# A change to a kernel

A Trainium2 kernel in Tile. Each change is traced through the code before it is run; then its result is given, and at the end why.

## The inputs

From the reference program:

~~~python
D_MODEL = 1024
BATCH = 1
SEQ = 128
DEPTH = 2
DEC_BATCH = 1
DEC_SEQ = 512
PAST_LEN = 128
GRID_W = 64
N_HEADS = 8
N_KV_HEADS = 2
HEAD_DIM = 64
Q_W = N_HEADS * HEAD_DIM
KV_W = N_KV_HEADS * HEAD_DIM
AXIS_DIM = HEAD_DIM // 2
ROPE_THETA = 10000.0
Q_BLOCK = 128
CONV_W = 512
CONV_K = 31
POOL_W = 512
POOL_GROUPS = 4
POOL_GC = POOL_W // POOL_GROUPS
POOL_WINDOWS = (2, 4, 8, 16)
SGU_W = 512
SGU_GROUPS = 4
SGU_GC = SGU_W // SGU_GROUPS
SGU_CHUNK = 128
BRANCH_W = 512
N_BRANCH = 4
D_FF = 4 * D_MODEL
IN_W = Q_W + 2 * KV_W + 2 * CONV_W + POOL_W + 2 * SGU_W
EPS = 1e-6
kernel_name = "hybrid_diffusion_prefix_trunk_step"
_drawn_inputs = setup_inputs
def setup_inputs(seed: int = 0) -> dict:
    key = jax.random.key(seed)
    ks = jax.random.split(key, 32)
    f32 = jnp.float32
    def nrm(k, shape, scale):
        return jax.random.normal(k, shape, f32) * scale
    D = D_MODEL
    return {
        'x_prompt': nrm(ks[0], (BATCH, SEQ, D), 1.0),
        'x_sample': nrm(ks[1], (DEC_BATCH, DEC_SEQ, D), 1.0),
        'cache_k': nrm(ks[2], (DEC_BATCH, DEPTH, PAST_LEN, N_KV_HEADS, HEAD_DIM), 1.0),
        'cache_v': nrm(ks[3], (DEC_BATCH, DEPTH, PAST_LEN, N_KV_HEADS, HEAD_DIM), 1.0),
        'c': nrm(ks[4], (DEC_BATCH, D), 1.0),
        'c_ctx': nrm(ks[5], (D,), 1.0),
        'w_mod': nrm(ks[6], (DEPTH, D, 6 * D), 0.5 * D ** -0.5),
        'b_mod': nrm(ks[7], (DEPTH, 6 * D), 0.01),
        'norm1_g': 1.0 + nrm(ks[8], (DEPTH, D), 0.05),
        'w_in': nrm(ks[9], (DEPTH, D, IN_W), D ** -0.5),
        'q_norm_g': 1.0 + nrm(ks[10], (DEPTH, HEAD_DIM), 0.05),
        'k_norm_g': 1.0 + nrm(ks[11], (DEPTH, HEAD_DIM), 0.05),
        'conv_w': nrm(ks[12], (DEPTH, CONV_K, CONV_W), CONV_K ** -0.5),
        'conv_b': nrm(ks[13], (DEPTH, CONV_W), 0.01),
        'conv_ln_g': 1.0 + nrm(ks[14], (DEPTH, CONV_W), 0.05),
        'conv_ln_b': nrm(ks[15], (DEPTH, CONV_W), 0.01),
        'pool_w': nrm(ks[16], (DEPTH, POOL_GROUPS, POOL_GC, POOL_GC), POOL_GC ** -0.5),
        'pool_scale': 1.0 + nrm(ks[17], (DEPTH, POOL_W), 0.05),
        'sgu_norm_g': 1.0 + nrm(ks[18], (DEPTH, SGU_W), 0.05),
        'sgu_w': nrm(ks[19], (DEPTH, SGU_GROUPS, SGU_CHUNK, SGU_CHUNK), SGU_CHUNK ** -0.5),
        'sgu_b': 1.0 + nrm(ks[20], (DEPTH, SGU_GROUPS, SGU_CHUNK), 0.01),
        'w_branch': nrm(ks[21], (DEPTH, N_BRANCH, BRANCH_W, D), BRANCH_W ** -0.5),
        'w_gate': nrm(ks[22], (DEPTH, D, N_BRANCH * D), D ** -0.5),
        'b_gate': nrm(ks[23], (DEPTH, N_BRANCH * D), 0.01),
        'w_out': nrm(ks[24], (DEPTH, D, D), D ** -0.5),
        'norm2_g': 1.0 + nrm(ks[25], (DEPTH, D), 0.05),
        'w_mlp_in': nrm(ks[26], (DEPTH, D, D_FF), D ** -0.5),
        'w_mlp_out': nrm(ks[27], (DEPTH, D_FF, D), D_FF ** -0.5),
        'final_norm_g': 1.0 + nrm(ks[28], (D,), 0.05),
    }
def setup_inputs(seed=0):
    import zlib
    import numpy as np
    out = dict(_drawn_inputs(seed))
    spreads = {}
    factors = {'cache_k': 8.0,
     'cache_v': 8.0,
     'q_norm_g': 8.0,
     'conv_b': 8.0,
     'conv_ln_g': 7.008,
     'conv_ln_b': 8.0,
     'pool_scale': 5.563,
     'sgu_norm_g': 7.077,
     'sgu_b': 8.0,
     'b_gate': 8.0}
    for name, (base, spread) in spreads.items():
        noise = np.random.default_rng([zlib.crc32(name.encode()), seed]).standard_normal(out[name].shape)
        drawn = base * np.exp(spread * noise) if base else spread * noise
        out[name] = __import__('jax').numpy.asarray(drawn.astype(out[name].dtype))
    for name, factor in factors.items():
        out[name] = (out[name] * factor).astype(out[name].dtype)
    return out
~~~

## The kernel

This version passes the check below.

~~~python
from contextlib import ExitStack, contextmanager
import numpy as np
import concourse.bass as bass
import concourse.tile as tile
from concourse import mybir
from concourse._compat import with_exitstack
F32 = mybir.dt.float32
F32R = mybir.dt.float32r
AF = mybir.ActivationFunctionType
ALU = mybir.AluOpType
AX = mybir.AxisListType
P = 128
D = 1024
KC = D // P
DEPTH = 2
SEQ = 128
LAT = 512
T = SEQ + LAT
TH = T // 2
PAST = 128
NH, NKV, HD = 8, 2, 64
HE = HD // 2
CONV_W, CONV_K = 512, 31
PADC = CONV_K // 2
CB = PADC + SEQ + PADC + LAT + PADC
CO = SEQ + PADC + LAT
NG = 4
WINDOWS = (2, 4, 8, 16)
PP = 8
PB = PP + SEQ + PP + LAT + PP
DFF = 4096
EPS = 1e-6
GRID_W = 64
CONV_LATER = 6000
DMA_AHEAD = 4
FILL = 1.4
TCARGS = dict(schedule_with_timeline_sim=True)
SEGS = ((0, SEQ, 1), (SEQ, T, 0))
HALVES = ((0, TH), (TH, T))
P0 = 512 - TH
BR_ORDER = (0, 3, 2, 1)
def _order():
    r = [("q", i) for i in range(4)] + [("k", 0), ("v", 0)] + [("a", i) for i in range(8)]
    gate = lambda b: [("g", b, m) for m in range(8)]
    branch = lambda b: [("b", b, m) for m in range(4)]
    r += gate(0) + [("sv", i) for i in range(4)] + branch(0) + [("u", i) for i in range(4)]
    r += gate(3) + [("p", i) for i in range(4)] + branch(3)
    r += gate(2) + branch(2) + gate(1) + branch(1)
    r += [("o", m) for m in range(8)] + [("i", 0, j) for j in range(8)]
    for b in range(4):
        if b < 3:
            r += [("i", b + 1, j) for j in range(8)]
        r += [("f", b, m) for m in range(8)]
    return r
ORDER = _order()
NS = len(ORDER)
C_BMOD, C_N1, C_N2, C_BG = 0, 48, 56, 64
C_CW, C_CB, C_LG, C_LB, C_PS = 96, 220, 224, 228, 232
C_QE, C_QO, C_KG, C_KS, C_FG = 236, 237, 238, 239, 240
NC = 248
def _f(x):
    return x.bitcast(F32)
def _run(g):
    try:
        while True:
            next(g)
    except StopIteration as e:
        return e.value
def _weave(main, other, ratio):
    live, due = [main, other], 0.0
    while live:
        due += ratio
        while main in live and (due >= 1 or other not in live):
            due -= 1
            if next(main, StopIteration) is StopIteration:
                live.remove(main)
        if other in live and next(other, StopIteration) is StopIteration:
            live.remove(other)
@with_exitstack
def trunk(ctx, tc, a, o):
    nc = tc.nc
    vec, act, pool, pe, sp = nc.vector, nc.scalar, nc.gpsimd, nc.tensor, nc.sync
    uid = [0]
    def nm(s):
        uid[0] += 1
        return f"{s}{uid[0]}"
    def opened(name):
        return tc.tile_pool(name=name, bufs=1, reuse_waits="tile")
    cst = ctx.enter_context(tc.tile_pool(name="cst", bufs=1))
    wp = ctx.enter_context(tc.tile_pool(name="wp", bufs=1))
    hp = ctx.enter_context(tc.tile_pool(name="hp", bufs=1))
    sm = ctx.enter_context(tc.tile_pool(name="sm", bufs=1))
    ctx.enter_context(tc.manual_schedule(engines={mybir.EngineType.PE, mybir.EngineType.SP}))
    def maker(p, tag, bufs, width):
        def mk(n=width, dt=F32, base=tag):
            return p.tile([P, n], dt, tag=tag, bufs=bufs, padded_shape=[P, width], name=nm(base))
        return mk
    hslot = maker(hp, "h", 16, T)
    gx = maker(hp, "gx", 8, T)
    tmp = maker(hp, "tmp", 6, CB)
    acc = []
    @contextmanager
    def banks(**bufs):
        with tc.tile_pool(name=nm("acc"), bufs=1, space=bass.MemoryType.PSUM, reuse_waits="tile") as p:
            acc.append((p, bufs))
            yield
            acc.pop()
    def psum(tag):
        p, bufs = acc[-1]
        return p.tile([P, 512 if tag in ("pt", "po") else 1024], F32, tag=tag, bufs=bufs[tag], name=nm(tag))
    def small(n, dt=F32, bufs=16):
        return sm.tile([P, n], dt, tag=f"sm{n}", bufs=bufs, name=nm("sm"))
    def const(n, name, dt=F32):
        return cst.tile([P, n], dt, tag=name, name=name)
    @contextmanager
    def later(n):
        save = tc.cur_priority
        tc.cur_priority = save + n
        yield
        tc.cur_priority = save
    ident, ones_d, ones_c, ones_q, ones_k = (const(P, n) for n in ("ident", "ones_d", "ones_c", "ones_q", "ones_k"))
    pfix = const(NG * 32, "pfix")
    epsc = const(4, "epsc")
    cvec = const(2 * KC, "cvec")
    silu = const(KC * 32, "silu")
    modc = [const(96, f"mod{l}") for l in range(DEPTH)]
    lcol = [const(NC, f"cols{l}") for l in range(DEPTH)]
    bgh = const(32, "bgh")
    cw = const(4 * CONV_K, "cw")
    sp.dma_start(out=cvec, in_=a["cvec"])
    x = [gx(base="x") for _ in range(KC)]
    for c in range(KC):
        pool.dma_start(out=x[c], in_=a["x"][c])
    for l in range(DEPTH):
        pool.dma_start(out=lcol[l], in_=a["cols"][l])
    for t, n in ((ident, "ident"), (ones_q, "ones_q"), (ones_k, "ones_k"), (pfix, "pfix")):
        pool.dma_start(out=t, in_=a[n])
    for n, e in enumerate((EPS, HD * EPS)):
        vec.memset(epsc[:, n:n + 1], e)
    eps1, eps_q = (epsc[:, n:n + 1] for n in range(2))
    vec.memset(ones_d, 1.0 / D)
    vec.memset(ones_c, 1.0 / CONV_W)
    vec.memset(silu, 0.0)
    sv3 = silu.rearrange("p (k m) -> p k m", m=32)
    th, t2 = small(2 * KC), small(2 * KC)
    act.activation(th, cvec, AF.Tanh, scale=0.5)
    vec.scalar_tensor_tensor(t2, th, 1.0, cvec, ALU.add, ALU.mult)
    vec.tensor_scalar(sv3[:, :, 0:2], t2.rearrange("p (k s) -> p k s", s=2), 0.5, None, ALU.mult)
    qd = [tc.dram_tile([NH, 4, HE, T], F32, name=f"qd{l}") for l in range(DEPTH)]
    kd = [tc.dram_tile([2, P, T], F32, name=f"kd{l}") for l in range(DEPTH)]
    xd = tc.dram_tile([KC, P, T], F32, name="xd")
    order = [(l, s) for l in range(DEPTH) for s in range(NS)]
    nxt = {"dma": 0, "split": 0, "use": 0}
    raws, ready = {}, {}
    split_on = [vec]
    def raw_tile():
        return wp.tile([P, 1024], F32, tag="raw", bufs=3, name=nm("raw"))
    def split(src, mk, n, eng=None, mkl=None):
        h, lo = mk(n, F32R, "h"), (mkl or mk)(n, F32R, "l")
        act.activation(h, src, AF.Copy)
        (eng or vec).tensor_tensor(lo, src, _f(h), ALU.subtract)
        return h, lo
    wh_, wl_ = maker(wp, "wh", 3, 1024), maker(wp, "wl", 3, 1024)
    def advance(i):
        last = len(order) - 1
        while nxt["dma"] <= min(i + DMA_AHEAD, last):
            l, s = order[nxt["dma"]]
            r = raw_tile()
            sp.dma_start(out=r, in_=a["slabs"][l, s])
            raws[nxt["dma"]] = r
            nxt["dma"] += 1
        while nxt["split"] <= min(i + 2, last):
            n = nxt["split"]
            ready[n] = split(raws.pop(n), wh_, 1024, split_on[0], wl_)
            nxt["split"] += 1
    def use(*key):
        i = nxt["use"]
        assert ORDER[order[i][1]] == key, (key, ORDER[order[i][1]])
        nxt["use"] += 1
        advance(i)
        return tuple(w.rearrange("p (k c) -> p k c", c=P) for w in ready.pop(i))
    def step(v, w, kk, xk, first, last):
        (wh, wl), (xh, xl) = w, xk
        for pi, (w_, x_) in enumerate(((wh, xh), (wh, xl), (wl, xh))):
            for c0, c1 in HALVES:
                pe.matmul(v[:, c0:c1], w_[:, kk, :], x_[:, c0:c1], start=first and pi == 0, stop=last and pi == 2)
    def mtile(w, acts, k0=0):
        v = psum("ps")[:, P0:P0 + T]
        for k, xk in enumerate(acts):
            step(v, w, k0 + k, xk, k == 0, k == len(acts) - 1)
            yield
        return v
    def mtiles(keys, acts):
        vs = [psum(t)[:, P0:P0 + T] for t in ("ps", "ps", "sc")]
        ws = [use(*key) for key in keys]
        for k, xk in enumerate(acts):
            for v, w in zip(vs, ws):
                step(v, w, k, xk, k == 0, k == len(acts) - 1)
            yield
        return vs
    def mm3(dst, w, xk, first, last):
        (wh, wl), (xh, xl) = w, xk
        pe.matmul(dst, wh, xh, start=first, stop=False)
        pe.matmul(dst, wh, xl, start=False, stop=False)
        pe.matmul(dst, wl, xh, start=False, stop=last)
    def rstd_from(v, n, eps_t, eps, mk):
        r, u = mk(n, F32, "r"), mk(n, F32, "u")
        act.activation(r, v, AF.Abs_reciprocal_sqrt, bias=eps_t)
        vec.scalar_tensor_tensor(u, r, -0.5, r, ALU.mult, ALU.mult)
        vec.scalar_tensor_tensor(u, v, eps, u, ALU.add, ALU.mult)
        vec.scalar_tensor_tensor(r, u, 1.5, r, ALU.add, ALU.mult)
        return r
    def colsum(ones, src, n=T):
        hn = (n + 1) // 2
        v = psum("sc")[:, 512 - hn:512 - hn + n]
        for c0, c1 in ((0, hn), (hn, n)):
            pe.matmul(v[:, c0:c1], ones, src[:, c0:c1], start=True, stop=True)
        return v
    def sumsq(acc, xk, n, mk):
        q = mk(n, F32, "sq")
        act.activation(q, xk, AF.Square)
        if acc is None:
            return q
        vec.tensor_tensor(acc, acc, q, ALU.add)
        return acc
    def mod3(l, v):
        return modc[l].rearrange("p (v c s) -> p v c s", v=6, s=2)[:, v]
    def mod_steps(l, g):
        loads = [(k, j) for k in range(KC) for j in range(2)]
        got = {}
        def fetch(n):
            if n < len(loads):
                k, j = loads[n]
                got[n] = raw_tile()
                sp.dma_start(out=got[n], in_=a["w_mod"][l, k * P:(k + 1) * P, (2 * g + j) * D:(2 * g + j + 1) * D])
        fetch(0)
        yield
        t = psum("pt")
        for n, (k, j) in enumerate(loads):
            fetch(n + 1)
            r = got.pop(n)
            for hh in range(2):
                q = 2 * j + hh
                pe.matmul(t[32 * q:32 * q + 32], sv3[:, k, :], r[:, hh * 512:(hh + 1) * 512], start=k == 0, stop=k == KC - 1)
            yield
        rows = tmp(512)
        act.activation(rows, t, AF.Copy)
        yield
        tr = psum("pt")
        for nb in range(4):
            pe.transpose(tr[:, nb * P:(nb + 1) * P], rows[:, nb * P:(nb + 1) * P], ident)
        tv = tr.rearrange("p (n q m) -> p q n m", q=4, m=32)
        bm = lcol[l][:, C_BMOD:C_BMOD + 48].rearrange("p (v c) -> p v c", v=6)
        for q in range(4):
            v, c0 = 2 * g + q // 2, (q % 2) * 4
            vec.tensor_tensor(mod3(l, v)[:, c0:c0 + 4, :], tv[:, q, :, 0:2],
                              bm[:, v, c0:c0 + 4, None].to_broadcast([P, 4, 2]), ALU.add)
        yield
    side = []
    def tick():
        while side:
            if next(side[0], StopIteration) is not StopIteration:
                return
            side.pop(0)
    def flush():
        while side:
            tick()
    def scale_of(l, v, cg):
        s3 = small(2 * KC).rearrange("p (c s) -> p c s", s=2)
        vec.scalar_tensor_tensor(s3, mod3(l, v), 1.0, lcol[l][:, cg:cg + KC, None].to_broadcast([P, KC, 2]), ALU.add, ALU.mult)
        return s3
    def normed(ss, av, bv):
        r = rstd_from(colsum(ones_d, ss), T, eps1, EPS, tmp)
        out = []
        for c in range(KC):
            h0 = tmp(T)
            h, lo = hslot(T, F32R), hslot(T, F32R)
            for c0, c1, s in SEGS:
                vec.scalar_tensor_tensor(h0[:, c0:c1], x[c][:, c0:c1], av[:, c, s:s + 1], r[:, c0:c1], ALU.mult, ALU.mult)
            for c0, c1, s in SEGS:
                act.activation(h[:, c0:c1], h0[:, c0:c1], AF.Identity, bias=bv[:, c, s:s + 1])
            for c0, c1, s in SEGS:
                vec.scalar_tensor_tensor(lo[:, c0:c1], h0[:, c0:c1], bv[:, c, s:s + 1], _f(h)[:, c0:c1], ALU.add, ALU.subtract)
            out.append((h, lo))
        return out
    def qk(l, h, ap):
        lc = lcol[l]
        pt_ = maker(ap, "p", 6, T)
        rC, rS = gx(), gx()
        pool.dma_start(out=rC, in_=a["rope"][0])
        pool.dma_start(out=rS, in_=a["rope"][1])
        pr, sq = {}, {}
        def take_q(i, v):
            grp, e = divmod(i, 2)
            pr[i] = tmp(T)
            act.activation(pr[i], v, AF.Copy, scale=lc[:, (C_QE, C_QO)[e]:(C_QE, C_QO)[e] + 1])
            sq[grp] = sumsq(sq.get(grp), v, T, pt_)
        def rope_q(grp):
            r = rstd_from(colsum(ones_q, sq[grp]), T, eps_q, HD * EPS, pt_)
            cr, sr = gx(), gx()
            vec.tensor_tensor(cr, rC, r, ALU.mult)
            vec.tensor_tensor(sr, rS, r, ALU.mult)
            for e in range(2):
                m1, m2 = gx(), gx()
                vec.tensor_tensor(m1, pr[2 * grp], (cr, sr)[e], ALU.mult)
                vec.tensor_tensor(m2, pr[2 * grp + 1], (sr, cr)[e], ALU.mult)
                vec.tensor_tensor(m1, m1, m2, (ALU.subtract, ALU.add)[e])
                for part, y in enumerate(split(m1, pt_, T)):
                    pool.dma_start(out=qd[l][4 * grp:4 * grp + 4, 2 * part + e], in_=_f(y))
        for i, v in enumerate((yield from mtiles([("q", 0), ("q", 1), ("q", 2)], h))):
            take_q(i, v)
        v = yield from mtile(use("q", 3), h)
        take_q(3, v)
        rope_q(0)
        v = yield from mtile(use("k", 0), h)
        kp, kq = tmp(T), tmp(T)
        ss = sumsq(None, v, T, pt_)
        act.activation(kp, v, AF.Copy)
        rope_q(1)
        v = yield from mtile(use("v", 0), h)
        r = rstd_from(colsum(ones_k, ss), T, eps1, EPS, pt_)
        vec.tensor_tensor(kp, kp, r, ALU.mult)
        for b in range(2):
            pool.dma_start(out=kq[64 * b:64 * b + 64], in_=kp[64 - 64 * b:128 - 64 * b])
        vec.scalar_tensor_tensor(kp, kp, lc[:, C_KG:C_KG + 1], rC, ALU.mult, ALU.mult)
        pool.dma_start(out=o["nk"][l], in_=kp[:, 0:SEQ])
        vec.scalar_tensor_tensor(kq, kq, lc[:, C_KS:C_KS + 1], rS, ALU.mult, ALU.mult)
        vec.tensor_tensor(kp[0:64], kp[0:64], kq[0:64], ALU.subtract)
        vec.tensor_tensor(kp[64:128], kp[64:128], kq[64:128], ALU.add)
        for part, y in enumerate(split(kp, pt_, T)):
            pool.dma_start(out=kd[l][part], in_=_f(y))
        ks = [[ap.tile([P, T + PAST], F32R, tag="kk", bufs=4, name=nm("kk")) for _ in range(2)] for _ in range(NKV)]
        for kv in range(NKV):
            ck = tmp(PAST)
            pool.dma_start(out=ck, in_=a["ck"][l, kv])
            act.activation(ks[kv][0][:, T:], ck, AF.Copy)
            vec.tensor_tensor(ks[kv][1][:, T:], ck, _f(ks[kv][0])[:, T:], ALU.subtract)
            for part in range(2):
                src = kd[l][part].rearrange("(e v i) t -> v e i t", e=2, v=2)[kv]
                for rep in range(2):
                    pool.dma_start(out=_f(ks[kv][part])[64 * rep:64 * rep + 64, 0:T], in_=src)
        vf = tmp(T)
        act.activation(vf, v, AF.Copy)
        pool.dma_start(out=o["nv"][l], in_=vf[:, 0:SEQ])
        vt = ap.tile([P, 6 * 256], F32R, tag="vt", bufs=1, name=nm("vt"))
        v5, f5 = (z.rearrange("p (b v q d) -> p b v q d", b=6, v=2, q=2) for z in (vt, _f(vt)))
        cv = tmp(P)
        pool.dma_start(out=cv, in_=a["cv"][l])
        c3 = cv.rearrange("p (v d) -> p v d", v=2)
        for kv in range(NKV):
            act.activation(v5[:, 5, kv, 0, :], c3[:, kv, :], AF.Copy)
            vec.tensor_tensor(v5[:, 5, kv, 1, :], c3[:, kv, :], f5[:, 5, kv, 0, :], ALU.subtract)
        def v_rows():
            pt = psum("sc")
            for b in range(5):
                pe.transpose(pt[:, b * P:(b + 1) * P], vf[:, b * P:(b + 1) * P], ident)
            pv = pt[:, 0:T].rearrange("p (b v d) -> p b v d", b=5, v=2)
            for kv in range(NKV):
                act.activation(v5[:, 0:5, kv, 0, :], pv[:, :, kv, :], AF.Copy)
                vec.tensor_tensor(v5[:, 0:5, kv, 1, :], pv[:, :, kv, :], f5[:, 0:5, kv, 0, :], ALU.subtract)
        return ks, vt.rearrange("p (b v m) -> p b v m", b=6, v=2), v_rows
    def attention(l, ks, vt, ap, bo):
        pt_ = maker(ap, "p", 6, T)
        hmk, lmk = maker(ap, "pth", 3, 512), maker(ap, "ptl", 3, 512)
        qt_ = maker(ap, "q", 2, T)
        parts = {}
        def scores(hd, q):
            kh, kl = ks[hd // 4]
            out = parts.setdefault(hd, [])
            for qt in range(4):
                v = psum("sc")[:, P0:P0 + T]
                lq = q[:, SEQ + qt * P:SEQ + (qt + 1) * P]
                for pi, kk in enumerate((kh, kl)):
                    for c0, c1 in HALVES:
                        pe.matmul(v[:, c0:c1], lq, kk[:, SEQ + c0:SEQ + c1], start=pi == 0, stop=pi == 1)
                nmax, s_, p_ = small(1), small(1), pt_()
                vec.tensor_reduce(nmax, v, axis=AX.X, op=ALU.max, negate=True)
                act.activation(p_, v, AF.Exp, bias=nmax, accum_out=s_)
                vec.reciprocal(s_, s_)
                vec.tensor_scalar(p_, p_, s_, None, ALU.mult)
                out.append(p_)
                yield
        def values(hd, ps_):
            pp = []
            po = None
            for j in range(6):
                if j < 5:
                    pt = psum("pt")
                    for qt in range(4):
                        pe.transpose(pt[:, qt * P:(qt + 1) * P], ps_[qt][:, j * P:(j + 1) * P], ident)
                    pp.append(split(pt, hmk, 512, None, lmk))
                if j > 0:
                    if po is None:
                        po = psum("po")
                    for pi in range(2):
                        pe.matmul(po, vt[:, j, hd // 4, :], pp[j - 1][pi], start=j == 1 and pi == 0, stop=j == 5 and pi == 1)
                yield
            merge(po, 0, T - SEQ, hd, SEQ)
        def merge(po, b0, n, hd, c0):
            hf = slice(64 * (hd % 2), 64 * (hd % 2) + 64)
            t = tmp(512)
            act.activation(t[0:64, 0:n], po[64:128, b0:b0 + n], AF.Copy)
            s_ = tmp(512)
            vec.tensor_tensor(s_[hf, 0:n], po[0:64, b0:b0 + n], t[0:64, 0:n], ALU.add)
            bh, bl = bo[hd // 2]
            act.activation(bh[hf, c0:c0 + n], s_[hf, 0:n], AF.Copy)
            last[0] = vec.tensor_tensor(bl[hf, c0:c0 + n], s_[hf, 0:n], _f(bh)[hf, c0:c0 + n], ALU.subtract).ins
        def context(kv):
            kh, kl = ks[kv]
            q = qt_(512, F32R)
            pool.dma_start(out=_f(q).rearrange("p (h t) -> p h t", h=4),
                           in_=qd[l][4 * kv:4 * kv + 4].rearrange("h e i t -> (e i) h t")[:, :, 0:SEQ])
            v = psum("sc")[:, 0:512]
            for i in range(4):
                for pi, kk in enumerate((kh, kl)):
                    pe.matmul(v[:, i * P:(i + 1) * P], q[:, i * P:(i + 1) * P], kk[:, 0:SEQ], start=pi == 0, stop=pi == 1)
            yield
            v3 = v.rearrange("p (h t) -> p h t", h=4)
            nmax, s_, p_ = small(4), small(4), pt_(512)
            vec.tensor_reduce(nmax, v3, axis=AX.X, op=ALU.max, negate=True)
            for i in range(4):
                act.activation(p_[:, i * P:(i + 1) * P], v[:, i * P:(i + 1) * P], AF.Exp, bias=nmax[:, i:i + 1], accum_out=s_[:, i:i + 1])
            vec.reciprocal(s_, s_)
            p3 = p_.rearrange("p (h t) -> p h t", h=4)
            vec.tensor_tensor(p3, p3, s_[:, :, None].to_broadcast([P, 4, P]), ALU.mult)
            yield
            yield
            pt = psum("pt")
            for i in range(4):
                pe.transpose(pt[:, i * P:(i + 1) * P], p_[:, i * P:(i + 1) * P], ident)
            pp = split(pt, hmk, 512, None, lmk)
            yield
            yield
            po = psum("po")
            for pi in range(2):
                pe.matmul(po, vt[:, 0, kv, :], pp[pi], start=pi == 0, stop=pi == 1)
            for i in range(4):
                merge(po, i * P, P, 4 * kv + i, 0)
            yield
        def fetch(hd):
            q = qt_(T, F32R)
            pool.dma_start(out=_f(q), in_=qd[l][hd])
            return q
        def steps(g, n):
            for _ in range(n):
                try:
                    next(g)
                except StopIteration as e:
                    return e.value
                yield
        q = fetch(0)
        cur = scores(0, q)
        yield from steps(cur, 4)
        for hd in range(NH):
            done = parts[hd]
            if hd + 1 < NH:
                q = fetch(hd + 1)
                cur = scores(hd + 1, q)
                yield from steps(cur, 2)
            yield from values(hd, done)
            if hd + 1 < NH:
                yield from steps(cur, 2)
        yield from context(0)
        yield from context(1)
    def conv_in(l, c, h, cv):
        g = yield from mtile(use("a", 2 * c), h)
        t = tmp(T)
        act.activation(t, g, AF.Tanh, scale=0.5)
        v = yield from mtile(use("a", 2 * c + 1), h)
        b = cv(CB)
        for p0, p1 in ((0, PADC), (PADC + SEQ, 2 * PADC + SEQ), (CB - PADC, CB)):
            pool.memset(b[:, p0:p1], 0.0)
        for c0, c1, b0 in ((0, SEQ, PADC), (SEQ, T, 2 * PADC + SEQ)):
            vec.scalar_tensor_tensor(b[:, b0:b0 + c1 - c0], t[:, c0:c1], 1.0, v[:, c0:c1], ALU.add, ALU.mult)
        return b
    def conv_taps(l, c, b, cv):
        y = cv(CO)
        vec.tensor_scalar(y, b[:, 0:CO], cw[:, c * CONV_K:c * CONV_K + 1], lcol[l][:, C_CB + c:C_CB + c + 1], ALU.mult, ALU.add)
        for j in range(1, CONV_K):
            vec.scalar_tensor_tensor(y, b[:, j:j + CO], cw[:, c * CONV_K + j:c * CONV_K + j + 1], y, ALU.mult, ALU.add)
        return y
    def conv_out(l, ys, bo, mk):
        lc = lcol[l]
        s = mk(CO)
        vec.tensor_tensor(s, ys[0], ys[1], ALU.add)
        for y in ys[2:]:
            vec.tensor_tensor(s, s, y, ALU.add)
        yield
        m = colsum(ones_c, s, CO)
        ss = None
        for y in ys:
            vec.tensor_tensor(y, y, m, ALU.subtract)
            ss = sumsq(ss, y, CO, mk)
        yield
        r = rstd_from(colsum(ones_c, ss, CO), CO, eps1, EPS, mk)
        hg = small(2 * NG)
        vec.tensor_scalar(hg, lc[:, C_LG:C_LG + 2 * NG], 0.5, None, ALU.mult)
        for c, y in enumerate(ys):
            vec.tensor_tensor(y, y, r, ALU.mult)
            t = mk(CO)
            act.activation(t, y, AF.Tanh, scale=hg[:, c:c + 1], bias=hg[:, NG + c:NG + c + 1])
            vec.tensor_scalar(y, y, hg[:, c:c + 1], hg[:, NG + c:NG + c + 1], ALU.mult, ALU.add)
            z = mk(T)
            for c0, c1, b0 in ((0, SEQ, 0), (SEQ, T, SEQ + PADC)):
                n = c1 - c0
                vec.scalar_tensor_tensor(z[:, c0:c1], t[:, b0:b0 + n], 1.0, y[:, b0:b0 + n], ALU.add, ALU.mult)
            bo.append(split(z, bslot[0], T))
    def gelu2(v, n):
        q, t = tmp(n), tmp(n)
        act.activation(q, v, AF.Square)
        vec.tensor_scalar(q, q, 0.044715, 1.0, ALU.mult, ALU.add)
        vec.tensor_tensor(q, q, v, ALU.mult)
        act.activation(t, q, AF.Tanh, scale=float(np.sqrt(2.0 / np.pi)))
        vec.scalar_tensor_tensor(q, t, 1.0, v, ALU.add, ALU.mult)
        return q
    def sgu_v(l, h, mk):
        ac = [psum(t) for t in ("sc", "pt", "po", "ps")]
        dst = [ac[0][:, 0:512], ac[0][:, 512:1024], ac[1], ac[2], ac[3][:, 0:512]]
        gr, sb, wr = mk(512), mk(512), mk(512)
        for t, n in ((gr, "sgu_g"), (wr, "sgu_w"), (sb, "sgu_b")):
            pool.dma_start(out=t, in_=a[n][l])
        sw = split(wr, mk, 512)
        for s in range(4):
            wh, wl = (w.rearrange("p k c -> p (k c)") for w in use("sv", s))
            for b in range(5):
                for kk in range(2):
                    k = 2 * s + kk
                    hh, hl = (z[:, b * P:(b + 1) * P] for z in h[k])
                    ws = slice(kk * 512, (kk + 1) * 512)
                    for pi, (x_, w_) in enumerate(((hh, wh), (hh, wl), (hl, wh))):
                        pe.matmul(dst[b], x_, w_[:, ws], start=k == 0 and pi == 0, stop=k == KC - 1 and pi == 2)
                yield
        vs, s_ = [], small(5)
        for b in range(5):
            q = gelu2(dst[b], 512)
            g, t = mk(512), tmp(512)
            vec.tensor_copy(g, q)
            act.activation(t, q, AF.Square, accum_out=s_[:, b:b + 1])
            vs.append(g)
        vec.tensor_scalar(s_, s_, 1.0 / CONV_W, 4 * EPS, ALU.mult, ALU.add)
        r, u = small(5), small(5)
        act.activation(r, s_, AF.Abs_reciprocal_sqrt)
        vec.scalar_tensor_tensor(u, r, -0.5, r, ALU.mult, ALU.mult)
        vec.tensor_tensor(u, u, s_, ALU.mult)
        vec.scalar_tensor_tensor(r, u, 1.5, r, ALU.add, ALU.mult)
        vn = []
        for b in range(5):
            vec.scalar_tensor_tensor(vs[b], vs[b], r[:, b:b + 1], gr, ALU.mult, ALU.mult)
            vn.append(split(vs[b], mk, 512))
        return vn, sw, sb
    def sgu_out(g, vn, sw, sb, h):
        v = yield from mtile(use("u", g), h)
        us = gelu2(v, T)
        t = psum("sc")
        cs = slice(g * P, (g + 1) * P)
        for b in range(5):
            mm3(t[:, b * P:(b + 1) * P], tuple(z[:, cs] for z in vn[b]), tuple(z[:, cs] for z in sw), True, True)
        y = tmp(T)
        y3, t3 = (z.rearrange("p (b i) -> p b i", i=P) for z in (y, t[:, 0:T]))
        vec.tensor_tensor(y3, t3, sb[:, None, cs].to_broadcast([P, 5, P]), ALU.add)
        vec.scalar_tensor_tensor(y, y, 0.5, us, ALU.mult, ALU.mult)
        return split(y, bslot[0], T)
    def pool_in(g, h, mk):
        v = yield from mtile(use("p", g), h)
        b = tmp(PB)
        for p0, p1 in ((0, PP), (PP + SEQ, 2 * PP + SEQ), (PB - PP, PB)):
            pool.memset(b[:, p0:p1], 0.0)
        parts = ((0, SEQ, PP), (SEQ, T, 2 * PP + SEQ))
        for c0, c1, b0 in parts:
            act.activation(b[:, b0:b0 + c1 - c0], v[:, c0:c1], AF.Copy)
        w = WINDOWS[g]
        cur, n, st = b, PB, 1
        bufs = [tmp(PB), tmp(PB)]
        while st < w:
            n -= st
            nx = bufs[0]
            pool.tensor_tensor(nx[:, 0:n], cur[:, 0:n], cur[:, st:st + n], ALU.add)
            cur, st = nx, 2 * st
            bufs.reverse()
        off = PP - w // 2
        fx = pfix[:, g * 32:(g + 1) * 32]
        for f0, b0 in ((0, 0), (8, SEQ - 8), (16, SEQ + PP), (24, SEQ + PP + LAT - 8)):
            pool.tensor_tensor(cur[:, off + b0:off + b0 + 8], cur[:, off + b0:off + b0 + 8], fx[:, f0:f0 + 8], ALU.mult)
        z = tmp(T)
        for c0, c1, b0 in parts:
            o0 = b0 - PP + off
            vec.scalar_tensor_tensor(z[:, c0:c1], cur[:, o0:o0 + c1 - c0], 1.0 / w, b[:, b0:b0 + c1 - c0], ALU.mult, ALU.subtract)
        return split(z, mk, T)
    def pool_out(l, zs, pw):
        out = []
        for g in range(NG):
            v = yield from mtile([w.rearrange("p (g d) -> p g d", g=NG) for w in pw], [zs[g]], k0=g)
            h, lo = bslot[0](T, F32R), bslot[0](T, F32R)
            sc = lcol[l][:, C_PS + g:C_PS + g + 1]
            act.activation(h, v, AF.Copy, scale=sc)
            vec.scalar_tensor_tensor(lo, v, sc, _f(h), ALU.mult, ALU.subtract)
            out.append((h, lo))
        return out
    def gate(bi, m, h, gs):
        v = yield from mtile(use("g", bi, m), h)
        g = gx()
        act.activation(g, v, AF.Tanh, scale=0.5, bias=bgh[:, bi * 8 + m:bi * 8 + m + 1])
        gs.append(g)
    def branch(bi, gs, br, merged, mg):
        for mp in range(4):
            w = use("b", bi, mp)
            for m in (2 * mp, 2 * mp + 1):
                v = yield from mtile(w, br, k0=4 * (m % 2))
                if merged[m] is None:
                    merged[m] = mg()
                    vec.scalar_tensor_tensor(merged[m], gs[m], 1.0, v, ALU.add, ALU.mult)
                else:
                    vec.scalar_tensor_tensor(gs[m], gs[m], 1.0, v, ALU.add, ALU.mult)
                    pool.tensor_tensor(merged[m], merged[m], gs[m], ALU.add)
                tick()
    def gates(bi, h):
        gs = []
        for m in range(KC):
            _run(gate(bi, m, h, gs))
            tick()
        return gs
    def residual(xc, v, gv, c):
        for c0, c1, s in SEGS:
            vec.scalar_tensor_tensor(xc[:, c0:c1], v[:, c0:c1], gv[:, c, s:s + 1], xc[:, c0:c1], ALU.mult, ALU.add)
    bslot, last = [None], [None]
    ss = None
    for c in range(KC):
        ss = sumsq(ss, x[c], T, tmp)
    main = ExitStack()
    main.enter_context(banks(ps=2, sc=1, pt=1, po=1))
    side.append(mod_steps(0, 0))
    flush()
    for l in range(DEPTH):
        lc = lcol[l]
        h = normed(ss, scale_of(l, 1, C_N1), mod3(l, 0))
        vec.tensor_scalar(bgh, lc[:, C_BG:C_BG + 32], 0.5, None, ALU.mult)
        vec.tensor_scalar(cw, lc[:, C_CW:C_CW + 4 * CONV_K], 0.5, None, ALU.mult)
        split_on[0] = pool
        with opened(f"mx{l}") as mx:
            bslot[0] = maker(mx, "bo", 8, T)
            cv = maker(mx, "cv", 5, CB)
            merged, gs, ys = [None] * KC, [], []
            with opened(f"at{l}") as ap:
                ks, vt, v_rows = _run(qk(l, h, ap))
                for c in range(2):
                    ys.append(_run(conv_in(l, c, h, cv)))
                v_rows()
                at = [(bslot[0](T, F32R), bslot[0](T, F32R)) for _ in range(4)]
                def fill():
                    for c in range(2, 4):
                        ys.append((yield from conv_in(l, c, h, cv)))
                    for m in range(KC):
                        yield from gate(0, m, h, gs)
                main.close()
                with banks(ps=1, sc=1, pt=3, po=1):
                    _weave(fill(), attention(l, ks, vt, ap, at), FILL)
                main.enter_context(banks(ps=2, sc=1, pt=1, po=1))
            with later(CONV_LATER), tc.issue_after(last[0]):
                ys = [conv_taps(l, c, b, cv) for c, b in enumerate(ys)]
            with opened(f"mg{l}") as mgp:
                mg = maker(mgp, "mg", 8, T)
                with opened(f"sg{l}") as gp:
                    mk = maker(gp, "v", 15, 512)
                    vn, sw, sb = _run(sgu_v(l, h, mk))
                    _run(branch(0, gs, at, merged, mg))
                    sg = [_run(sgu_out(g, vn, sw, sb, h)) for g in range(NG)]
                side.extend([mod_steps(l, 1), mod_steps(l, 2)])
                gs = gates(3, h)
                with opened(f"pl{l}") as gp:
                    mk = maker(gp, "z", 8, T)
                    zs = [_run(pool_in(g, h, mk)) for g in range(NG)]
                    wmk = maker(gp, "pw", 3, 512)
                    wr = wmk(512)
                    pool.dma_start(out=wr, in_=a["pool_w"][l])
                    pw = split(wr, wmk, 512)
                    _run(branch(3, gs, sg, merged, mg))
                    gs = gates(2, h)
                    po = _run(pool_out(l, zs, pw))
                    _run(branch(2, gs, po, merged, mg))
                with opened(f"co{l}") as gp:
                    co = []
                    steps = conv_out(l, ys, co, maker(gp, "c", 8, CO))
                    next(steps)
                    gs = []
                    for m in range(KC):
                        _run(gate(1, m, h, gs))
                        tick()
                        if m in (0, 2):
                            next(steps, None)
                    _run(branch(1, gs, co, merged, mg))
                flush()
                g1 = small(2 * KC).rearrange("p (c s) -> p c s", s=2)
                vec.tensor_scalar(g1, mod3(l, 2), 0.5, None, ALU.mult)
                x = [gx(base="x") for _ in range(KC)]
                for c in range(KC):
                    pool.dma_start(out=x[c], in_=(a["x"] if l == 0 else xd)[c])
                mh = [split(m, hslot, T) for m in merged]
        split_on[0] = vec
        ss = None
        for m in range(KC):
            residual(x[m], _run(mtile(use("o", m), mh)), g1, m)
            ss = sumsq(ss, x[m], T, tmp)
        h = normed(ss, scale_of(l, 4, C_N2), mod3(l, 3))
        with opened(f"ml{l}") as mp:
            fslot = maker(mp, "f", 32, T)
            def relu2(v):
                r = tmp(T)
                act.activation(r, v, AF.Relu)
                vec.tensor_tensor(r, r, r, ALU.mult)
                return split(r, fslot, T)
            def mlp_in(b):
                out = []
                if b == 0:
                    out += [relu2(v) for v in _run(mtiles([("i", 0, j) for j in range(3)], h))]
                for j in range(len(out), 8):
                    out.append(relu2(_run(mtile(use("i", b, j), h))))
                return out
            f = mlp_in(0)
            if l + 1 < DEPTH:
                side.append(mod_steps(l + 1, 0))
            ss = None
            for b in range(4):
                fn = mlp_in(b + 1) if b < 3 else None
                for m in range(KC):
                    residual(x[m], _run(mtile(use("f", b, m), f)), mod3(l, 5), m)
                    tick()
                    if b == 3:
                        ss = sumsq(ss, x[m], T, tmp)
                        if l + 1 < DEPTH:
                            pool.dma_start(out=xd[m], in_=x[m])
                f = fn
        flush()
    r = rstd_from(colsum(ones_d, ss), T, eps1, EPS, tmp)
    main.close()
    for c in range(KC):
        y = tmp(T)
        vec.scalar_tensor_tensor(y, x[c], lcol[0][:, C_FG + c:C_FG + c + 1], r, ALU.mult, ALU.mult)
        sp.dma_start(out=o["y"][c], in_=y)
def _kslab(w):
    k = w.shape[0] // P
    return w.reshape(k, P, w.shape[1]).transpose(1, 0, 2).reshape(P, -1)
def _slab(key, w):
    kind, i2 = key[0], 2 * np.arange(HE)
    o1 = NH * HD
    o2 = o1 + P
    o3 = o2 + P
    o4 = o3 + 2 * CONV_W
    o5 = o4 + 512
    if kind == "g":
        c = key[1] * D + key[2] * P
        return _kslab(w["w_gate"][:, c:c + P])
    if kind == "b":
        return np.concatenate([_kslab(w["w_branch"][key[1]][:, m * P:(m + 1) * P]) for m in (2 * key[2], 2 * key[2] + 1)], axis=1)
    if kind == "o":
        return _kslab(w["w_out"][:, key[1] * P:(key[1] + 1) * P])
    if kind == "i":
        c = key[1] * 1024 + key[2] * P
        return _kslab(w["w_mlp_in"][:, c:c + P])
    if kind == "f":
        return _kslab(w["w_mlp_out"][key[1] * 1024:(key[1] + 1) * 1024, key[2] * P:(key[2] + 1) * P])
    n = key[1]
    if kind == "sv":
        return _kslab(w["w_in"][2 * n * P:(2 * n + 2) * P, o5 + 512:o5 + 1024])
    cols = {
        "q": lambda: np.concatenate([h * HD + i2 + n % 2 for h in range(4 * (n // 2), 4 * (n // 2) + 4)]),
        "k": lambda: np.concatenate([o1 + kv * HD + i2 + e for e in range(2) for kv in range(2)]),
        "v": lambda: np.arange(o2, o3),
        "a": lambda: o3 + (CONV_W if n % 2 == 0 else 0) + (n // 2) * P + np.arange(P),
        "p": lambda: o4 + n * P + np.arange(P),
        "u": lambda: o5 + n * P + np.arange(P),
    }[kind]()
    return _kslab(w["w_in"][:, cols])
def _slabs(w):
    return np.stack([_slab(k, w) for k in ORDER])
def _col(v):
    return np.asarray(v).reshape(-1, P).T
def _cols(l, i):
    t = np.zeros((P, NC), np.float32)
    t[:, C_BMOD:C_BMOD + 48] = _col(i["b_mod"][l])
    t[:, C_N1:C_N1 + 8] = _col(i["norm1_g"][l])
    t[:, C_N2:C_N2 + 8] = _col(i["norm2_g"][l])
    t[:, C_BG:C_BG + 32] = _col(i["b_gate"][l])
    t[:, C_CW:C_CW + 124] = i["conv_w"][l].reshape(CONV_K, 4, P).transpose(2, 1, 0).reshape(P, -1)
    t[:, C_CB:C_CB + 4] = _col(i["conv_b"][l])
    t[:, C_LG:C_LG + 4] = _col(i["conv_ln_g"][l])
    t[:, C_LB:C_LB + 4] = _col(i["conv_ln_b"][l])
    t[:, C_PS:C_PS + 4] = _col(i["pool_scale"][l])
    qg, kg = i["q_norm_g"][l], i["k_norm_g"][l]
    t[:, C_QE] = np.tile(qg[0::2], 4)
    t[:, C_QO] = np.tile(qg[1::2], 4)
    t[:, C_KG] = np.concatenate([kg[0::2]] * 2 + [kg[1::2]] * 2)
    t[:, C_KS] = np.concatenate([kg[1::2]] * 2 + [kg[0::2]] * 2)
    t[:, C_FG:C_FG + 8] = _col(i["final_norm_g"])
    return t
def _shape_constants():
    n = np.arange(LAT)
    inv = np.float32(10000.0) ** (-np.arange(0, HE, 2, dtype=np.float32) / np.float32(HE))
    ang = np.concatenate([(n // GRID_W).astype(np.float32)[:, None] * inv,
                          (n % GRID_W).astype(np.float32)[:, None] * inv], axis=1)
    rope = np.zeros((2, P, T), np.float32)
    rope[0, :, :SEQ] = 1.0
    rope[0, :, SEQ:] = np.tile(np.cos(ang).T, (4, 1))
    rope[1, :, SEQ:] = np.tile(np.sin(ang).T, (4, 1))
    fix = np.ones((P, NG, 32), np.float32)
    for g, w in enumerate(WINDOWS):
        for f0, n_, t0 in ((0, SEQ, 0), (8, SEQ, SEQ - 8), (16, LAT, 0), (24, LAT, LAT - 8)):
            t = np.arange(t0, t0 + 8)
            cnt = np.clip(t - w // 2 + w, 0, n_) - np.clip(t - w // 2, 0, n_)
            fix[:, g, f0:f0 + 8] = (w / cnt).astype(np.float32)
    p = np.arange(P)
    oq = (p[:, None] // 32 == p[None] // 32).astype(np.float32)
    ok = ((p[:, None] // 32) % 2 == (p[None] // 32) % 2).astype(np.float32) / HD
    return {"rope": rope, "pfix": fix.reshape(P, -1), "ones_q": oq, "ones_k": ok, "ident": np.eye(P, dtype=np.float32)}
def _arrays(i):
    x = np.concatenate([i["x_prompt"][0].T, i["x_sample"][0].T], axis=1)
    r = {"x": x.reshape(KC, P, T)}
    r["cvec"] = np.stack([_col(i["c"][0]), _col(i["c_ctx"])], axis=2).reshape(P, -1)
    r["w_mod"] = i["w_mod"]
    ws = ("w_in", "w_gate", "w_branch", "w_out", "w_mlp_in", "w_mlp_out")
    r["slabs"] = np.stack([_slabs({k: i[k][l] for k in ws}) for l in range(DEPTH)])
    r["cols"] = np.stack([_cols(l, i) for l in range(DEPTH)])
    ck = i["cache_k"][0].transpose(0, 2, 3, 1).reshape(DEPTH, NKV, HE, 2, PAST).transpose(0, 1, 3, 2, 4)
    r["ck"] = np.concatenate([ck, ck], axis=2).reshape(DEPTH, NKV, P, PAST)
    r["cv"] = i["cache_v"][0].reshape(DEPTH, PAST, P)
    r["sgu_g"] = np.repeat(i["sgu_norm_g"][:, None, :], P, axis=1)
    r["sgu_w"] = i["sgu_w"].transpose(0, 3, 1, 2).reshape(DEPTH, P, 512)
    r["sgu_b"] = np.repeat(i["sgu_b"].reshape(DEPTH, 1, 512), P, axis=1)
    r["pool_w"] = i["pool_w"].transpose(0, 2, 1, 3).reshape(DEPTH, P, 512)
    r.update(_shape_constants())
    return {k: np.ascontiguousarray(v) for k, v in r.items()}
_OUTS = {"y": (KC, P, T), "nk": (DEPTH, P, SEQ), "nv": (DEPTH, P, SEQ)}
def kernel(**inputs):
    import concourse.bacc as _bacc
    from concourse.bass_utils import run_bass_kernel_spmd as _run
    arrays = {f"in_{k}": v for k, v in _arrays({k: np.asarray(v) for k, v in inputs.items()}).items()}
    nc = _bacc.Bacc("TRN2", target_bir_lowering=False, num_devices=1)
    a = {k[3:]: nc.dram_tensor(k, v.shape, mybir.dt.from_np(v.dtype), kind="ExternalInput").ap() for k, v in arrays.items()}
    o = {k: nc.dram_tensor(f"out_{k}", s, F32, kind="ExternalOutput").ap() for k, s in _OUTS.items()}
    with tile.TileContext(nc, **TCARGS) as tc:
        trunk(tc, a, o)
    r = _run(nc, [arrays], core_ids=[0]).results[0]
    y = r["out_y"].reshape(D, T).T
    nk = r["out_nk"].reshape(DEPTH, 2, NKV, HE, SEQ).transpose(0, 4, 2, 3, 1).reshape(1, DEPTH, SEQ, NKV, HD)
    nv = r["out_nv"].reshape(DEPTH, NKV, HD, SEQ).transpose(0, 3, 1, 2)[None]
    return y[None, :SEQ], y[None, SEQ:], nk, nv
~~~

## The check

Each version is built for the chip and then run in the instruction-level simulator with its race detector on. The run must end, and the outputs must be finite and agree with the reference within bounds. A version can fail by a data race, a semaphore race, a deadlock, NaN or inf, wrong values, a read of memory that it has not written, or a refusal by the build. The simulator fills memory that was never written with NaN and refuses most reads of bytes that still belong to an earlier tile. Tile gives a tile its slot at its first write; tiles of one tag take their slots in the order in which the code first writes them, while other ready work may be reordered; a deadlock over slots is found when the kernel is built.

## Change 1, to the kernel above

~~~diff
--- before.py
+++ after.py
@@ -33,7 +33,7 @@
 GRID_W = 64
 CONV_LATER = 6000
 DMA_AHEAD = 4
-FILL = 1.4
+FILL = 0.7
 TCARGS = dict(schedule_with_timeline_sim=True)
 SEGS = ((0, SEQ, 1), (SEQ, T, 0))
 HALVES = ((0, TH), (TH, T))
@@ -108,7 +108,8 @@
     def psum(tag):
         p, bufs = acc[-1]
         return p.tile([P, 512 if tag in ("pt", "po") else 1024], F32, tag=tag, bufs=bufs[tag], name=nm(tag))
-    def small(n, dt=F32, bufs=16):
+    def small(n, dt=F32):
+        bufs = 16 if n == 1 else 6
         return sm.tile([P, n], dt, tag=f"sm{n}", bufs=bufs, name=nm("sm"))
     def const(n, name, dt=F32):
         return cst.tile([P, n], dt, tag=name, name=name)
@@ -285,7 +286,7 @@
         return out
     def qk(l, h, ap):
         lc = lcol[l]
-        pt_ = maker(ap, "p", 6, T)
+        pt_ = maker(ap, "p", 8, T)
         rC, rS = gx(), gx()
         pool.dma_start(out=rC, in_=a["rope"][0])
         pool.dma_start(out=rS, in_=a["rope"][1])
@@ -360,42 +361,35 @@
                 vec.tensor_tensor(v5[:, 0:5, kv, 1, :], pv[:, :, kv, :], f5[:, 0:5, kv, 0, :], ALU.subtract)
         return ks, vt.rearrange("p (b v m) -> p b v m", b=6, v=2), v_rows
     def attention(l, ks, vt, ap, bo):
-        pt_ = maker(ap, "p", 6, T)
-        hmk, lmk = maker(ap, "pth", 3, 512), maker(ap, "ptl", 3, 512)
-        qt_ = maker(ap, "q", 2, T)
-        parts = {}
-        def scores(hd, q):
-            kh, kl = ks[hd // 4]
-            out = parts.setdefault(hd, [])
+        pt_ = maker(ap, "p", 8, T)
+        hmk, lmk = maker(ap, "pth", 2, 512), maker(ap, "ptl", 2, 512)
+        qt_ = maker(ap, "q", 3, 512)
+        parts, halves = {}, {}
+        def scores(hd, qt, q):
+            v = psum("sc")[:, P0:P0 + T]
+            lq = q[:, qt * P:(qt + 1) * P]
+            for pi, kk in enumerate(ks[hd // 4]):
+                for c0, c1 in HALVES:
+                    pe.matmul(v[:, c0:c1], lq, kk[:, SEQ + c0:SEQ + c1], start=pi == 0, stop=pi == 1)
+            nmax, s_, p_ = small(1), small(1), pt_()
+            vec.tensor_reduce(nmax, v, axis=AX.X, op=ALU.max, negate=True)
+            act.activation(p_, v, AF.Exp, bias=nmax, accum_out=s_)
+            vec.reciprocal(s_, s_)
+            vec.tensor_scalar(p_, p_, s_, None, ALU.mult)
+            parts[hd, qt] = p_
+        def turn(hd, j):
+            pt = psum("pt")
             for qt in range(4):
-                v = psum("sc")[:, P0:P0 + T]
-                lq = q[:, SEQ + qt * P:SEQ + (qt + 1) * P]
-                for pi, kk in enumerate((kh, kl)):
-                    for c0, c1 in HALVES:
-                        pe.matmul(v[:, c0:c1], lq, kk[:, SEQ + c0:SEQ + c1], start=pi == 0, stop=pi == 1)
-                nmax, s_, p_ = small(1), small(1), pt_()
-                vec.tensor_reduce(nmax, v, axis=AX.X, op=ALU.max, negate=True)
-                act.activation(p_, v, AF.Exp, bias=nmax, accum_out=s_)
-                vec.reciprocal(s_, s_)
-                vec.tensor_scalar(p_, p_, s_, None, ALU.mult)
-                out.append(p_)
-                yield
-        def values(hd, ps_):
-            pp = []
-            po = None
-            for j in range(6):
-                if j < 5:
-                    pt = psum("pt")
-                    for qt in range(4):
-                        pe.transpose(pt[:, qt * P:(qt + 1) * P], ps_[qt][:, j * P:(j + 1) * P], ident)
-                    pp.append(split(pt, hmk, 512, None, lmk))
-                if j > 0:
-                    if po is None:
-                        po = psum("po")
-                    for pi in range(2):
-                        pe.matmul(po, vt[:, j, hd // 4, :], pp[j - 1][pi], start=j == 1 and pi == 0, stop=j == 5 and pi == 1)
-                yield
-            merge(po, 0, T - SEQ, hd, SEQ)
+                pe.transpose(pt[:, qt * P:(qt + 1) * P], parts[hd, qt][:, j * P:(j + 1) * P], ident)
+            halves[hd, j] = split(pt, hmk, 512, None, lmk)
+        def values(hd, j):
+            if j == 0:
+                parts["po"] = psum("po")
+            po = parts["po"]
+            for pi in range(2):
+                pe.matmul(po, vt[:, 1 + j, hd // 4, :], halves[hd, j][pi], start=j == 0 and pi == 0, stop=j == 4 and pi == 1)
+            if j == 4:
+                merge(po, 0, T - SEQ, hd, SEQ)
         def merge(po, b0, n, hd, c0):
             hf = slice(64 * (hd % 2), 64 * (hd % 2) + 64)
             t = tmp(512)
@@ -414,9 +408,8 @@
             for i in range(4):
                 for pi, kk in enumerate((kh, kl)):
                     pe.matmul(v[:, i * P:(i + 1) * P], q[:, i * P:(i + 1) * P], kk[:, 0:SEQ], start=pi == 0, stop=pi == 1)
-            yield
             v3 = v.rearrange("p (h t) -> p h t", h=4)
-            nmax, s_, p_ = small(4), small(4), pt_(512)
+            nmax, s_, p_ = small(4), small(4), tmp(512)
             vec.tensor_reduce(nmax, v3, axis=AX.X, op=ALU.max, negate=True)
             for i in range(4):
                 act.activation(p_[:, i * P:(i + 1) * P], v[:, i * P:(i + 1) * P], AF.Exp, bias=nmax[:, i:i + 1], accum_out=s_[:, i:i + 1])
@@ -424,44 +417,39 @@
             p3 = p_.rearrange("p (h t) -> p h t", h=4)
             vec.tensor_tensor(p3, p3, s_[:, :, None].to_broadcast([P, 4, P]), ALU.mult)
             yield
-            yield
             pt = psum("pt")
             for i in range(4):
                 pe.transpose(pt[:, i * P:(i + 1) * P], p_[:, i * P:(i + 1) * P], ident)
             pp = split(pt, hmk, 512, None, lmk)
-            yield
             yield
             po = psum("po")
             for pi in range(2):
                 pe.matmul(po, vt[:, 0, kv, :], pp[pi], start=pi == 0, stop=pi == 1)
             for i in range(4):
                 merge(po, i * P, P, 4 * kv + i, 0)
-            yield
         def fetch(hd):
-            q = qt_(T, F32R)
-            pool.dma_start(out=_f(q), in_=qd[l][hd])
+            q = qt_(512, F32R)
+            pool.dma_start(out=_f(q), in_=qd[l].rearrange("h e i t -> h (e i) t")[hd, :, SEQ:T])
             return q
-        def steps(g, n):
-            for _ in range(n):
-                try:
-                    next(g)
-                except StopIteration as e:
-                    return e.value
+        side_units = {4: context(0), 6: context(1)}
+        q = fetch(0)
+        for hd in range(NH + 1):
+            nq = fetch(hd + 1) if hd + 1 < NH else None
+            for u in ("S0", "T0", "S1", "T1", "V0", "S2", "T2", "V1", "S3", "T3", "V2", "T4", "V3", "V4"):
+                i = int(u[1])
+                if u[0] == "S" and hd < NH:
+                    scores(hd, i, q)
+                elif u[0] == "T" and hd:
+                    turn(hd - 1, i)
+                elif u[0] == "V" and hd:
+                    values(hd - 1, i)
+                else:
+                    continue
                 yield
-        q = fetch(0)
-        cur = scores(0, q)
-        yield from steps(cur, 4)
-        for hd in range(NH):
-            done = parts[hd]
-            if hd + 1 < NH:
-                q = fetch(hd + 1)
-                cur = scores(hd + 1, q)
-                yield from steps(cur, 2)
-            yield from values(hd, done)
-            if hd + 1 < NH:
-                yield from steps(cur, 2)
-        yield from context(0)
-        yield from context(1)
+                if hd in side_units and u in ("T0", "T3", "V4"):
+                    next(side_units[hd], None)
+                    yield
+            q = nq
     def conv_in(l, c, h, cv):
         g = yield from mtile(use("a", 2 * c), h)
         t = tmp(T)
~~~

### Trace

1. Hunks in order.
 - `FILL` goes from 1.4 to 0.7: only the weave ratio.
 - `small`: tags sm4, sm5, sm8 and sm16 go from 16 slots to 6; sm1 keeps 16.
 - `qk`: tag "p" goes from 6 to 8 slots of 2560 B.
 - `attention`: "p" has 8 slots, "pth" and "ptl" 2 each, "q" 3 of 2048 B. `scores`, `turn` and `values` become single steps.
 - `context`: three steps, and its probability tile comes from "tmp".
 - `fetch`: loads only columns SEQ:T of `qd`.
 - The driver: nine rounds of a 14-entry list, with `side_units` in rounds 4 and 6.

2. Is any small tile live beyond six slots? sm16 holds `th`, `t2`, then `scale_of` and `g1` tiles, with few live together. sm8 holds one `hg` per layer, sm5 holds `s_`, `r`, `u`, and sm4 holds two per context. No caller passes `bufs=`. Closed.

3. SBUF space at the attention peak, with each tile rounded to 32 B.
 - cst: five squares 2560, pfix 512, epsc 32, cvec 64, silu 1024, mod 768, cols 1984, bgh 128, cw 512, giving 7584.
 - wp: 9 × 4096 = 36864.
 - hp: `maker` uses `tag=tag`, and `base` alters only the name, so x shares "gx". That gives 40960 + 20480 + 6 × 2752 = 77952.
 - sm: 512 + 6 × (64+32+32+32) = 1472.
 - mx: 20480 + 5 × 2752 = 34240.
 - at: p 20480, kk 12288, vt 6144, pth 4096, ptl 4096, q 6144, giving 53248.
 The sum is 211360 B. The Trainium skill's SBUF page gives about 208 KiB usable, which leaves about 1,500 B. The attention peak was 210912 B before, so growth is 448 B. The sgu phase now needs 20480 + 30720 = 51200 in place of the 53248, which is lower. It fits, though "about" leaves a small doubt.

4. Does the new `fetch` deliver the bytes that `scores` expects? `qd[l]` is [8,4,32,640]; "(e i)" merges to 128, and `[hd, :, SEQ:T]` is 128 × 512. `lq = q[:, qt * P:(qt + 1) * P]` at qt=0 is old column SEQ, and at qt=3 ends at 512. The split query rows were written by `rope_q` through the same tracked DRAM tile. Closed by those indices.

5. Values indices: the old `vt[:, j]` with `pp[j - 1]`, j=1..5, becomes `vt[:, 1 + j]` with `halves[hd, j]`, j=0..4. Start is on j=0, pi=0, and stop on j=4, pi=1. `turn` j=0 transposes columns 0:128 of the scores, which are keys SEQ:SEQ+128, block 1. j=4 gives block 5, the cache. Both match.

6. Driver rounds. Round 0 runs only S0..S3 of head 0, since T and V need `hd`. Round 4 runs all 14 for scores 4 and values 3. Round 8 has S false and falls through to `continue`, while T0..T4 and V0..V4 serve head 7. Every head gets five turns and five values.

7. Can "p" run out? In round 1, S0..S3 take slots 5 to 8 beside head 0's four. Round 2's S0 needs head 0's first slot, whose last reader is T4 of round 1, earlier in PE order. With eight slots no cycle forms. Round 8 allocates none.

8. Can two "pth" slots hold the normal sequence? T0, T1, V0, T2, V1, T3, V2, T4, V3, V4: V0 frees before T2, V1 before T3, V2 before T4. Two live at most.

9. Does the context unit break that count? Its second step runs after T3, when halves 2 and 3 are both live, and `pp = split(pt, hmk, 512, None, lmk)` wants a third pair. Its first write must wait for V2, later in the code on PE. Does V2 wait for it? PE order is T3 transposes, context transposes, V2, T4 transposes, V3, V4, context's po matmuls. Context transposes need only a "pt" bank. V2 reads halves 2, already produced, so it completes and frees a pair for context. T4's split then waits for V3, which reads halves 3 and needs nothing of T4's split. V4 then has halves 4, and the po matmuls have `pp`. The waits run late but never round in a circle.

10. "pt" has three banks in that stretch: T3, context and T4 take one each. T4's bank was last T2's, whose split is complete for V2. Round 5's T0 takes the bank T3's split released. Closed.

11. "po" has one bank, held from V0 to the merge in V4. Context's third step follows V4, so its `psum("po")` waits only for that merge, and the next V0 waits for context's merges. "sc" has one slot: context's step 1 comes after S0, whose Exp needs only ACT and VectorE work; S1 waits for context's four Exps. Banks total 2+2+3+1 = 8.

12. Context step count: yields remain after the normalising multiply and after the split, so three `next` calls at T0, T3 and V4 finish it. The third ends with the default `None`. Context 0 therefore merges heads 0..3 and context 1 heads 4..7, covering columns 0:SEQ of all four branch pairs. Each part writes disjoint columns or partitions of `bo`.

13. "q": round 4 has q4, q5 and context's q, exactly three; q3 ended with S3 of round 3. Round 5's q6 reuses context's or q4's slot, both finished. "tmp" has six: context `p_`, one conv tanh tile and two merge tiles fit, and every first write follows PE work in the same code order.

14. Weave: attention makes 4+98+10+6 = 118 steps, against roughly 96 for fill. At 0.7, fill finishes after attention, and the `other not in live` condition drains it. `last[0]` is set by head 7's merge, a valid instruction for `issue_after`. The gates take eight "gx" slots, free after `qk`. The `use` order within fill is unchanged.

15. Weighing: the riskiest access is the context split with two "pth" slots in use; it closes because `values(hd - 1, 2)` is ahead of everything that needs the context result on PE. The next risk is the space margin of about 1,500 B. No ordering, index or lifetime fault was found, so the forecast is that the version passes.

Verdict before the run: it passes the check (chance of passing: 84 in 100).

### Result

The version passed the check.

## Why change 1 passed

A near version deadlocked:

~~~text
DeadlockException: Deadlock detected!
Tile q334_1722 (needed by I-1723, InstDMACopy from kernel.py::404) is waiting for a slot of tag 'q' of pool 'at0' (bufs=2); all of that tag's slots are held by q284_1514, q324_1689.
Tile h362_1852 (needed by I-1854, InstActivation from kernel.py::160) is waiting for a slot of tag 'wh' of pool 'wp' (bufs=3); all of that tag's slots are held by h266_1414, h298_1559, h331_1711.
Tile raw399_2013 (needed by I-2014, InstDMACopy from kernel.py::169) is waiting for a slot of tag 'raw' of pool 'wp' (bufs=3); all of that tag's slots are held by raw297_1557, raw330_1709, raw361_1850.
[cut]
~~~

From that version to this one:

~~~diff
--- before.py
+++ after.py
@@ -109,5 +109,6 @@
         p, bufs = acc[-1]
         return p.tile([P, 512 if tag in ("pt", "po") else 1024], F32, tag=tag, bufs=bufs[tag], name=nm(tag))
-    def small(n, dt=F32, bufs=16):
+    def small(n, dt=F32):
+        bufs = 16 if n == 1 else 6
         return sm.tile([P, n], dt, tag=f"sm{n}", bufs=bufs, name=nm("sm"))
     def const(n, name, dt=F32):
@@ -363,5 +364,5 @@
         pt_ = maker(ap, "p", 8, T)
         hmk, lmk = maker(ap, "pth", 2, 512), maker(ap, "ptl", 2, 512)
-        qt_ = maker(ap, "q", 2, 512)
+        qt_ = maker(ap, "q", 3, 512)
         parts, halves = {}, {}
         def scores(hd, qt, q):
@@ -408,5 +409,4 @@
                 for pi, kk in enumerate((kh, kl)):
                     pe.matmul(v[:, i * P:(i + 1) * P], q[:, i * P:(i + 1) * P], kk[:, 0:SEQ], start=pi == 0, stop=pi == 1)
-            yield
             v3 = v.rearrange("p (h t) -> p h t", h=4)
             nmax, s_, p_ = small(4), small(4), tmp(512)
@@ -418,10 +418,8 @@
             vec.tensor_tensor(p3, p3, s_[:, :, None].to_broadcast([P, 4, P]), ALU.mult)
             yield
-            yield
             pt = psum("pt")
             for i in range(4):
                 pe.transpose(pt[:, i * P:(i + 1) * P], p_[:, i * P:(i + 1) * P], ident)
             pp = split(pt, hmk, 512, None, lmk)
-            yield
             yield
             po = psum("po")
@@ -430,5 +428,4 @@
             for i in range(4):
                 merge(po, i * P, P, 4 * kv + i, 0)
-            yield
         def fetch(hd):
             q = qt_(512, F32R)
@@ -450,7 +447,6 @@
                     continue
                 yield
-                if hd in side_units and i % 2 == 0:
-                    if next(side_units[hd], StopIteration) is StopIteration:
-                        del side_units[hd]
+                if hd in side_units and u in ("T0", "T3", "V4"):
+                    next(side_units[hd], None)
                     yield
             q = nq
~~~

The most exposed point is the context unit in rounds 4 and 6. When `context(0)` first runs in round 4, `q` for head 4 still has S1 to S3 to serve, head 5's tile has been fetched, and the unit allocates its own. That makes three live tiles of tag "q". `qt_ = maker(ap, "q", 3, 512)` gives each a slot.

PE is in `manual_schedule`, so it issues in code order, and the context score matmuls stand between S0 and S1. With two slots, the context DMA waits for head 4's tile. That tile is released only after S3, S3 is behind the context matmuls on PE, and those matmuls need the DMA's data.

The near version has `qt_ = maker(ap, "q", 2, 512)`. Its message shows `q334_1722`, needed by an `InstDMACopy`, waiting while `q284_1514` and `q324_1689` hold all slots. These are likely the context, head 4 and head 5 tiles. The waits on 'wh' and 'raw' fit weight work stalled behind the same PE queue.

The driver's new condition does not remove the need: `i % 2 == 0` fired after S0, and "T0" still precedes S1. The slot rule comes from the message and the stated Tile behaviour; the PE order comes from the code. The original kernel was protected because it ran both contexts after all the heads. The new placement with two slots is not run.

On a chip. No chip run of this version is shown, and a pass in the simulator leaves that open.

The trace in hindsight. The forecast was right. Step 13 had the "q" count: "q4, q5 and context's q, exactly three", matching the three slots. It did not follow the circle that two slots would form, and step 15 ranked the "pth" pair as riskiest. Steps 8 and 9 do close that pair through V2.

The recounts agree: 211360 B, about 1,500 B of margin, 448 B of growth, eight PSUM banks, and 118 attention steps against 96 for fill. The passing build settles the doubt in step 3 about "about 208 KiB" for this layout.

To carry over. When a unit that allocates from a shared tag is moved inside a prefetching loop on a manually ordered engine, count the current, prefetched and inserted tiles live at its first step. Then check whether the release it would wait for stands behind it on that engine.
